# A change to a kernel

A Trainium2 kernel in raw Bass. Each change is traced through the code before it is run; then its result is given, and at the end why.

## The inputs

From the reference program:

~~~python
D_MODEL = 2048
BATCH = 1
SEQ = 256
DEPTH = 1
HEAD_DIM = 128
N_ATT_HEADS = 8
N_KV_GROUPS = 2
HEADS_PER_GROUP = N_ATT_HEADS // N_KV_GROUPS
ATT_WIDTH = N_ATT_HEADS * HEAD_DIM
KV_WIDTH = N_KV_GROUPS * HEAD_DIM
N_CONV_GROUPS = 8
CONV_WIDTH = N_CONV_GROUPS * HEAD_DIM
MIX_WIDTH = ATT_WIDTH + CONV_WIDTH
N_MIX_GROUPS = N_ATT_HEADS + N_CONV_GROUPS
N_BRANCH = 3
CMP_BLOCK = 32
CMP_STRIDE = 16
CMP_HIDDEN = 512
SLC_BLOCK = 64
N_SELECT = 16
WINDOW = 512
Q_BLOCK = 128
CONV_K = 3
PEER_HEADS = 8
N_KEYS = 128
N_EXPERTS = N_KEYS * N_KEYS
PEER_QDIM = 256
PEER_HALF = PEER_QDIM // 2
PEER_TOPK = 16
TOKEN_CHUNK = 128
ALPHA = (2.0 * DEPTH) ** 0.25
BETA = (8.0 * DEPTH) ** -0.25
LN_EPS = 1e-5
RMS_EPS = 1e-6
NEG_INF = -1e30
FORCE_BONUS = 1e4
SPLIT_SIZES = (ATT_WIDTH, KV_WIDTH, KV_WIDTH, KV_WIDTH, KV_WIDTH, KV_WIDTH, KV_WIDTH,
               N_ATT_HEADS * N_BRANCH, CONV_WIDTH, CONV_WIDTH, CONV_WIDTH)
IN_WIDTH = sum(SPLIT_SIZES)
def setup_inputs(seed: int = 0) -> dict:
    key = jax.random.key(seed)
    ks = jax.random.split(key, 24)
    L, D = DEPTH, D_MODEL
    nrm = lambda k, shape, sc: jax.random.normal(k, shape, jnp.float32) * sc
    col_scale = np.concatenate([
        np.ones(ATT_WIDTH), np.ones(KV_WIDTH), np.full(KV_WIDTH, BETA), np.ones(KV_WIDTH),
        np.full(KV_WIDTH, BETA), np.ones(KV_WIDTH), np.full(KV_WIDTH, BETA),
        np.ones(N_ATT_HEADS * N_BRANCH), np.full(CONV_WIDTH, BETA), np.ones(CONV_WIDTH),
        np.ones(CONV_WIDTH)]).astype(np.float32)
    return {
        'x': nrm(ks[0], (BATCH, SEQ, D), 1.0),
        'w_in': nrm(ks[1], (L, D, IN_WIDTH), D ** -0.5) * jnp.asarray(col_scale),
        'cmp_k_pos': nrm(ks[2], (L, CMP_BLOCK, HEAD_DIM), 0.1),
        'cmp_k_w1': nrm(ks[3], (L, CMP_BLOCK * HEAD_DIM, CMP_HIDDEN), (CMP_BLOCK * HEAD_DIM) ** -0.5),
        'cmp_k_b1': nrm(ks[4], (L, CMP_HIDDEN), 0.01),
        'cmp_k_w2': nrm(ks[5], (L, CMP_HIDDEN, HEAD_DIM), CMP_HIDDEN ** -0.5),
        'cmp_v_pos': nrm(ks[6], (L, CMP_BLOCK, HEAD_DIM), 0.1),
        'cmp_v_w1': nrm(ks[7], (L, CMP_BLOCK * HEAD_DIM, CMP_HIDDEN), (CMP_BLOCK * HEAD_DIM) ** -0.5),
        'cmp_v_b1': nrm(ks[8], (L, CMP_HIDDEN), 0.01),
        'cmp_v_w2': nrm(ks[9], (L, CMP_HIDDEN, HEAD_DIM), CMP_HIDDEN ** -0.5),
        'conv_w': nrm(ks[10], (L, CONV_K, CONV_WIDTH), 0.5),
        'head_norm_g': 1.0 + nrm(ks[11], (L, MIX_WIDTH), 0.02),
        'w_out': nrm(ks[12], (L, MIX_WIDTH, D), BETA * MIX_WIDTH ** -0.5),
        'ln1_g': 1.0 + nrm(ks[13], (L, D), 0.02),
        'ln1_b': nrm(ks[14], (L, D), 0.01),
        'w_query': nrm(ks[15], (L, D, PEER_HEADS * PEER_QDIM), D ** -0.5),
        'sub_keys': nrm(ks[16], (L, PEER_HEADS, 2, N_KEYS, PEER_HALF), PEER_HALF ** -0.5),
        'expert_u': nrm(ks[17], (L, N_EXPERTS, D), D ** -0.5),
        'expert_v': nrm(ks[18], (L, N_EXPERTS, D), BETA),
        'ln2_g': 1.0 + nrm(ks[19], (L, D), 0.02),
        'ln2_b': nrm(ks[20], (L, D), 0.01),
    }
def setup_inputs(seed=0):
    import zlib
    import numpy as np
    out = dict(_drawn_inputs(seed))
    spreads = {}
    factors = {'cmp_k_pos': 3.051, 'cmp_k_b1': 31.207, 'cmp_v_b1': 2.96, 'ln2_g': 8.508, 'ln2_b': 16.746}
    for name, (base, spread) in spreads.items():
        noise = np.random.default_rng([zlib.crc32(name.encode()), seed]).standard_normal(out[name].shape)
        drawn = base * np.exp(spread * noise) if base else spread * noise
        out[name] = __import__('jax').numpy.asarray(drawn.astype(out[name].dtype))
    for name, factor in factors.items():
        out[name] = (out[name] * factor).astype(out[name].dtype)
    return out
~~~

## The kernel

This version passes the check below. Parts that the changes do not touch are left out, as marked.

~~~python
import concourse.bass as bass
from concourse import mybir
F32 = mybir.dt.float32
# ... lines 4 to 9 stand in the diff
P = 128
D = 2048
SEQ = 256
KC = D // P
# ... lines 14 to 23 left out
NCMP = (SEQ - 32) // 16 + 1
CHID = 512
NKEY = 128
# ... lines 27 to 33 stand in the diff
V0_PICKS = TOPK * PH
PE_PICKS = V0_PICKS + TOPK
RD = 8
# ... lines 37 to 52 stand in the diff
JOBS = [(0, (0,)), (1, (0,)), (0, (1,)), (1, (1,))] + [(h, (0, 1)) for h in range(2, PH)]
QBANK = (4, 2)
# ... lines 55 to 72 left out
ORDER = item_table()
# ... lines 74 to 79 left out
def O(j, i):
    return ITEM["O", j, i]
def done(t):
    return T(t, 7) + 1
def chunk_end(n):
# ... lines 85 to 90 stand in the diff
    act_tiles = [i for i in range(TILES) if kind_of(i) in "KVQC"]
    dve_tiles = [i for i in range(TILES) if kind_of(i) in "cUB"]
    return ("acc_act", act_tiles.index(t) + 1) if t in act_tiles else ("acc_dve", dve_tiles.index(t) + 1)
TAP_AT = {7: ((8, 2), (8, 3), (8, 4)), 10: ((12, 0), (12, 2), (12, 3)), 17: ((19, 0), (19, 2), (19, 3)),
          20: ((21, 5), (21, 6), (21, 7))}
def build(nc, x, w_in, cmp_k_pos, cmp_k_w1, cmp_k_b1, cmp_k_w2, cmp_v_pos, cmp_v_w1, cmp_v_b1, cmp_v_w2,
# ... lines 97 to 104 left out
    base = (nc.sbuf_base + 511) // 512 * 512
    top = [base]
    def at(name, shape, dt, offset=None):
        n = 2 if dt is BF16 else 4
        for s in shape[1:]:
            n *= s
        if offset is None:
            offset, top[0] = top[0], top[0] + (n + 31) // 32 * 32
        assert offset + n <= nc.sbuf_usable_end, name
        return nc.alloc_sbuf_tensor_at(name, shape, dt, offset=offset)
    K = 1024
    o_act = top[0]
# ... lines 117 to 124 left out
    oc = o_ring + 16 * K
    top[0] = oc + 128 * K
    xh = at("xh", [P, 2, D], F32, oc + 16 * K)
# ... lines 128 to 179 left out
    w2 = at("w2", [P, 2, 4, HD], F32, oc + 58 * K)
    gw_hl = at("gw_hl", [P, KC, 64], F32R, oc + 48 * K)
    gw = at("gw", [P, KC, 24], F32, oc + 52 * K)
    g_raw = at("g_raw", [56, SEQ], F32, oc + 54 * K)
    hT = at("hT", [P, KC, HTW], F32, o_act)
    mixr = at("mixr", [P, KC, P], F32, o_act + 16 * K + 512)
# ... lines 186 to 191 stand in the diff
    rpos = [oc + 104 * K]
    def rtmp(name, shape, dt=F32):
# ... lines 194 to 213 left out
    eid = at("eid", [P, NU, TOPK], U32, o_lo)
    b_val = at("b_val", [P, NU, TOPK], F32, o_lo + 1 * K)
    b_id = at("b_id", [P, 2, NU, TOPK], F32, o_lo + 2 * K)
    u_dot = at("u_dot", [P, NU, TOPK], F32, o_lo + 4 * K)
    gate = at("gate", [P, NU, TOPK], F32, o_lo + 5 * K)
    n_max = at("n_max", [P, NU], F32, o_lo + 6 * K)
    g_sum = at("g_sum", [P, NU], F32, o_lo + 6 * K + 64)
    g_inv = at("g_inv", [P, NU], F32, o_lo + 6 * K + 128)
# ... lines 222 to 227 left out
    stT = at("stT", [2, 2, P], F32, o_lo + 11 * K)
    pickT = at("pickT", [P, 2, 3, P], F32, o_lo + 6 * K + 512)
# ... lines 230 to 245 stand in the diff
    ident = at("ident", [P, P], F32)
    ident_a = at("ident_a", [P, P], F32)
    iota_key = at("iota_key", [P, NKEY], F32)
    iota_row = at("iota_row", [P, FD], F32)
    iota16 = iota_key[:, 0:16]
# ... lines 251 to 258 left out
    psum_all = nc.alloc_psum_tensor("psum_all", [P, 8, 512], F32)
    bank = [psum_all[:, i, :] for i in range(8)]
    names = """s_ident s_const s_small s_cw2 s_skeys s_lnrow s_ln2row s_out
        tr_done tr_hi tr_lo params_T params_ok s_gw gw_hi_ok gw_ready gate_mm graw_ok gateT_mm gsum_ok gate_sig gates_ok
        blk_raw blk_hi_ok blk_ready hid_mm hraw_ok hsum_mm hid_ready hidT_mm hidT_ok cmp_mm cmp_ok
        hi_done lo_done slot_used acc_act acc_dve
        qk_done biased exps probs_ready pt_done pt_act pt_dve o_done y_att
        squared y_conv norm_mm rms_ok mixf_ready mix_hi_ok mix_ready
# ... lines 267 to 273 stand in the diff
    s_wh = [nc.alloc_semaphore(f"s_wh{i}") for i in range(4)]
    s_w1 = [nc.alloc_semaphore(f"s_w1_{i}") for i in range(5)]
# ... lines 276 to 281 stand in the diff
        n = 1
        for s in shape:
            n *= s
        names_ = "abc"[:len(shape)]
        if len(shape) == 1:
            return bank[i][:, 0:n]
        return bank[i][:, 0:n].rearrange("p (%s) -> p %s" % (" ".join(names_), " ".join(names_)),
                                         **dict(zip(names_, shape)))
    def raw_item(n):
        key = ORDER[n]
# ... lines 292 to 298 left out
        before = [m for m in range(n) if JOBS[m][0] % 2 == JOBS[n][0] % 2]
# ... lines 300 to 310 left out
    def _(sp):
        def load_x(q):
            sp.dma_start(xh[:, :, 512 * q:512 * q + 512], x_v[:, :, 512 * q:512 * q + 512]).then_inc(s_x[q], 16)
        def load_tile(n):
# ... lines 315 to 317 left out
            if n >= 4:
                sp.wait_ge(S["lo_done"], chunk_end(n - 4))
# ... lines 320 to 335 left out
        def load_wq(j, q):
            for n in range(2):
                sp.dma_start(wq_ring[j % 2][:, q, 2 * n:2 * n + 2, :],
                             wq_v[:, 4 * q + 2 * n:4 * q + 2 * n + 2, 512 * j:512 * j + 512]
                             ).then_inc((s_wa, s_wb)[j % 2][q], 16)
        for j in range(4):
            for r in range(4):
                sp.wait_ge(S["lo_done"], chunk_end(2 * TILES + 4 * j + r - 4))
                k = KORD[j][4 * r]
                for m in range(2):
                    sp.dma_start(wo_ring[:, r, 2 * m:2 * m + 2, :],
                                 wout_v[:, k + 2 * m:k + 2 * m + 2, 512 * j:512 * j + 512]).then_inc(s_w[r], 16)
                if j == 2:
                    sp.wait_ge(S["sk_mm"], 4)
# ... lines 350 to 371 stand in the diff
            sp.dma_start(row[:, :], src.partition_broadcast(P).rearrange("p a d -> p (a d)")
# ... lines 373 to 379 stand in the diff
            sp.dma_start(out_v[:, 1, 512 * q:512 * q + 512], xh[:, 1, 512 * q:512 * q + 512]).then_inc(S["s_out"], 16)
        sp.wait_ge(S["s_out"], 16 * 5)
    @block.gpsimd
    def _(pool):
        nc.gpsimd.memset(ident[:, :], 0.0)
        pool.drain()
        nc.gpsimd.affine_select(out=ident[:, :], in_=ident[:, :], compare_op=ALU.not_equal, fill=1.0,
                                base=0, pattern=[[-1, P]], channel_multiplier=1).then_inc(S["s_ident"], 1)
# ... lines 388 to 397 left out
        for dst, src in small:
            pool.dma_start(dst, src).then_inc(S["s_small"], 16)
# ... lines 400 to 408 left out
        nc.gpsimd.memset(kc_all[:, :, :], 0.0)
        for h in range(NH):
# ... lines 411 to 417 stand in the diff
        pool.drain()
        nc.gpsimd.tensor_scalar(distc[:, :, :], distc[:, :, :], -15.5, None, ALU.add)
        nc.gpsimd.affine_select(out=dist1[:, :], in_=dist1[:, :], compare_op=ALU.is_ge, fill=MASKED,
                                base=128, pattern=[[-1, 256]], channel_multiplier=1)
        nc.gpsimd.affine_select(out=dist0[:, :], in_=dist0[:, :], compare_op=ALU.is_ge, fill=MASKED,
                                base=0, pattern=[[-1, 128]], channel_multiplier=1)
        pool.drain()
        nc.gpsimd.affine_select(out=distc[:, :, :], in_=distc[:, :, :], compare_op=ALU.is_ge, fill=MASKED,
                                base=-31, pattern=[[128, 2], [-16, 16]], channel_multiplier=1)
        nc.gpsimd.affine_select(out=validc[:, :, :], in_=validc[:, :, :], compare_op=ALU.is_ge, fill=0.0,
                                base=-31, pattern=[[128, 2], [-16, 16]], channel_multiplier=1)
# ... lines 429 to 448 left out
        pool.wait_ge(S["slot_used"], done(21))
        pool.dma_start(skeys[:, :, :], sub_keys[0].rearrange("h c n d -> n (h c) d")).then_inc(S["s_skeys"], 16)
        def gather_u(n, k):
            m = TOPK * n + k
            if k == 0:
# ... lines 454 to 485 stand in the diff
                for k in range(EARLY_V):
                    gather_v(0, k)
        sent = TOPK * AHEAD
        for m in range(EARLY_V, TOPK * NU):
            while sent < min(TOPK * NU, TOPK * AHEAD + (m + 1) * 5 // 4):
# ... lines 491 to 498 left out
    def _(pe):
# ... lines 500 to 688 left out
        units = (4, 4, 6, 6, 8, 8, 8, 8)
# ... lines 690 to 790 left out
        def transpose_stats(t, b):
            pe.wait_ge(S["std_ok"], t + 1)
            pe.wait_ge(S["mean_ok"], t + 1)
            nc.tensor.transpose(bank[b][0:2, 0:P], st2[:, t, :], ident[:, :]).then_inc(S["st_mm"], 1)
# ... lines 795 to 805 left out
        pe.wait_ge(S["hT_act"], 2)
        transpose_row(1, 8, 12, 0)
        pe.wait_ge(S["hT_act"], 3)
        transpose_row(1, 12, 16, 1)
        pe.wait_ge(S["hT_act"], 4)
        transpose_stats(1, 0)
        pe.wait_ge(S["hT_act"], 5)
        for n in range(2, len(JOBS)):
            pe.wait_ge(S["qp_ok"], same_bank_before(n))
            pe.wait_ge(S["gb_ok"], gb_count(same_bank_before(n) - 1))
            for c in range(2):
                for k in range(KC):
                    query_mm(n, c, k)
                if c == 0 and n > 2:
                    scores_of(n - 1)
# ... lines 821 to 844 stand in the diff
                if f == FD - 1 and (t == 0 or q >= 2):
                    ins.then_inc(S[("t0_sum", "t1_sum")[t]], 1)
            if t and f < FD - RD:
                ins.then_inc(S["dense_used"], 1)
        def sums_back(t):
            src = (sum0, sum1)[t]
# ... lines 851 to 858 stand in the diff
                dense_rows(0, (m - 93) // 2)
            if m == V0_PICKS:
                for c in range(KC):
                    ins = nc.tensor.matmul(bank[4 + c // 4][:, P * (c % 4):P * (c % 4) + P], xh[:, 0, P * c:P * c + P],
# ... lines 863 to 868 stand in the diff
            if m >= V0_PICKS + 5:
                dense_rows(1, m - V0_PICKS - 5)
# ... lines 871 to 882 stand in the diff
                sums_back(0)
                sums_back(1)
            pe.wait_ge(s_d[f % RD], 16 * (f // RD + 1))
            dense_mm(0, f)
            dense_mm(1, f)
        pe.wait_ge(S["diag_ok"], 1)
        for m in range(SPLIT, TOPK * NU):
            if m == SPLIT + 6:
# ... lines 891 to 899 stand in the diff
            if m < TOPK * NU - 1:
                ins.then_inc(S["v_left"], 1)
    @block.scalar
    def _(act):
        at_item = [0]
        def hi_to(end):
            while at_item[0] < end:
                n = at_item[0]
                key = ORDER[n]
                if key[0] == "C":
                    if key[1] % 2 == 0:
                        act.wait_ge(s_w1[key[1] // 2 % 5], 16 * (key[1] // 10 + 1))
# ... lines 912 to 917 left out
                if n >= RING:
                    act.wait_ge(S["slot_used"], n - RING + 1)
                nc.scalar.activation(w_hi[:, n % RING, :], raw_item(n), ACT.Copy).then_inc(S["hi_done"], 1)
# ... lines 921 to 925 left out
        def tile_out(t, dst, src, scale=1.0):
            act.wait_ge(S["slot_used"], done(t))
            nc.scalar.activation(dst, src, ACT.Copy, scale=scale).then_inc(S["acc_act"], 1)
# ... lines 929 to 1123 left out
        def gb_out(n):
            b = JOBS[n][0] % 2
            act.wait_ge(S["gb_mm"], gb_count(n))
            nc.scalar.activation(gb[0:2, b, :].rearrange("p (c n) -> p c n", c=2),
                                 psum_all[0:2, QBANK[b]:QBANK[b] + 2, 384:512], ACT.Copy).then_inc(S["gb_ok"], 1)
        def score_out(n):
            h, ts = JOBS[n]
            act.wait_ge(S["score_mm"], n + 1)
            if h == 3:
                act.wait_ge(S["h1_ok"], 1)
            nc.scalar.activation(scores[:, 2 * h + ts[0]:2 * h + ts[-1] + 1, :, :],
                                 bview(SBANK[h % 2], 2, 2, NKEY)[:, ts[0]:ts[-1] + 1, :, :], ACT.Copy
                                 ).then_inc(S["score_ok"], 1)
# ... lines 1137 to 1142 left out
        def expo_gate(n):
            act.wait_ge(S["ids_ok"], n + 2)
            nc.scalar.activation(b_val[:, n, :], b_val[:, n, :], ACT.Exp, bias=n_max[:, n:n + 1],
                                 scale=lnrs[:, n // PH:n // PH + 1], accum_out=g_sum[:, n:n + 1]).then_inc(S["exp_ok"], 1)
        def gelu_unit(n):
            act.wait_ge(S["dots_done"], TOPK * (n + 1))
            nc.scalar.activation(u_dot[:, n, :], u_dot[:, n, :], ACT.Gelu_apprx_tanh).then_inc(S["gelu_ok"], 1)
        def scaled(m):
# ... lines 1151 to 1158 stand in the diff
            for q in range(4):
                ins = nc.scalar.activation((sum0, sum1)[t][:, 4 * q:4 * q + 4, :].rearrange("p c t -> p (c t)"),
                                           bank[(4, 0)[t] + q][:, :], ACT.Copy)
            ins.then_inc(S["part_ok"], 1)
# ... lines 1163 to 1173 left out
        for n in range(2, len(JOBS)):
            query_out(n)
# ... lines 1176 to 1212 stand in the diff
            if b % 2 == 0:
                if b == 0:
# ... lines 1215 to 1231 stand in the diff
                dense_out(0, (m - 93) // 2)
            if m == V0_PICKS - 1:
# ... lines 1234 to 1241 stand in the diff
            build_out(b)
            if b == NG_T - 4:
                sums_out(1)
        gelu_unit(15)
        act.wait_ge(S["coef_ok"], NU)
        act.wait_ge(S["dense_used"], SUM0_AT + 1)
# ... lines 1248 to 1253 left out
    def _(dve):
        V = nc.vector
# ... lines 1256 to 1267 left out
        def blocks(kv):
            dve.wait_ge(S["slot_used"], done(kv))
            for g in range(NG):
                for hh in range(2):
                    src = bank[kv][:, 256 * g + 16 * hh:256 * g + 16 * hh + 240].rearrange("p (n s) -> p s n", s=16)
# ... lines 1273 to 1547 left out
        def ids(n):
# ... lines 1549 to 1589 left out
            for a in range(2):
                V.tensor_tensor(eq[:, a, :, :], eq[:, a, :, :],
                                t_idf[:, a, :].unsqueeze(1).to_broadcast([P, TOPK, 16]), ALU.mult)
            dve.drain()
            V.tensor_reduce(b_id[:, :, n, :], eq[:, :, :, :], AX.X, ALU.add)
            dve.drain()
            new = slice(0 if n else 8, TOPK)
            V.scalar_tensor_tensor(eid[:, n, new], b_id[:, 0, n, new], float(NKEY), b_id[:, 1, n, new], ALU.mult, ALU.add
# ... lines 1598 to 1640 stand in the diff
            dve.drain()
            V.bn_aggr(l2mv[:, t, :], l2st[:, t, :, :])
# ... lines 1643 to 1652 left out
        for n in range(NU):
            for k in range(TOPK):
# ... lines 1655 to 1657 left out
                if (n, k) == (0, 1):
                    dve.wait_ge(S["t1_mm"], 4)
# ... lines 1660 to 1663 left out
                if (n, k) == (0, 8):
                    inverse_std(1)
                    dve.wait_ge(S["yt_mm"], 9)
                    for half in range(2):
                        token_major(1, half)
                    dve.drain().then_inc(S["h1_ok"], 1)
# ... lines 1670 to 1681 stand in the diff
            if m == PE_PICKS + TOPK:
                gates_of(NU - 1)
            if m == TOPK * NU - 10:
                for q in range(4):
                    dve.wait_ge(S["t0_sum"], q + 1)
                    V.bn_stats(l2st[:, 0, q, :], bank[4 + q][:, :])
                stats_of(0)
            if m == TOPK * NU - 8:
# ... lines 1690 to 1694 left out
                V.scalar_tensor_tensor(y0[:, :], y0[:, :], l2rs[:, 0:1], ln2b_sb[:, :], ALU.mult, ALU.add
                                       ).then_inc(S["final_ok"], 1)
            if m == TOPK * NU - 3:
                dve.wait_ge(S["t1_sum"], 2)
# ... lines 1699 to 1704 left out
        for q in (2, 3, 0, 1):
            if q < 2:
                dve.wait_ge(S["t1_left"], q + 1)
# ... lines 1708 to 1736 left out
~~~

## The check

Each version is built for the chip and then run in the instruction-level simulator with its race detector on. The run must end, and the outputs must be finite and agree with the reference within bounds. A version can fail by a data race, a semaphore race, a deadlock, NaN or inf, wrong values, a read of memory that it has not written, or a refusal by the build. The simulator fills memory that was never written with NaN and refuses most reads of bytes that still belong to an earlier tile.

## Change 1, to the kernel above

~~~diff
--- before.py
+++ after.py
@@ -4,6 +4,7 @@
 F32R = mybir.dt.float32r
 BF16 = mybir.dt.bfloat16
 U32 = mybir.dt.uint32
+I32 = mybir.dt.int32
 ALU = mybir.AluOpType
 ACT = mybir.ActivationFunctionType
 AX = mybir.AxisListType
@@ -27,7 +28,12 @@
 TOPK = 16
 NU = 16
 RU = 8
+RU_X = 6
+U_WIDE = 126
 RV = 7
+RV_X = 6
+V_WIDE = 90
+RX = 2
 AHEAD = 4
 EARLY_V = 4
 PH = 8
@@ -37,16 +43,20 @@
 SPLIT = TOPK * NU - 12
 HALF = D // 2
 FD = 40
-FA = 24
+FX = 16
+FG = FD - FX
 ROWS = (NKEY - FD) * NKEY
+ROWS_X = (NKEY - FX) * NKEY
+X_FIRST = 24
+LATE_AT = 112
 SUM0_AT = 8
 G_TOK = 8
 NG_T = P // G_TOK
-PICKS = (P, P - 2 * TOPK)
 IDS_AT = {(0, 4): 1, (8, 9): 10, (9, 1): 11, (9, 9): 12, (10, 1): 13, (10, 9): 14, (11, 1): 15}
 IDS_AT.update({(n, 1): n + 1 for n in range(1, 9)})
 UNIT_AT = {(64 * (n - 3) + 4) // 5 + 4: n for n in range(4, 13)}
 HOT0_AT = {178 + 5 * b // 2: b for b in range(NG_T)}
+WEIGH0_AT = {max(HOT0_AT) + 2 + i: NG_T - 2 + i for i in range(2)}
 HOT1_AT = {14 * TOPK + 5 + 3 * b // 2: b for b in range(NG_T)}
 HTW = SEQ + 2
 TCOL = (slice(0, P), slice(P + 2, SEQ + 2))
@@ -85,6 +95,17 @@
     return T(n // 2, 4 * (n % 2) + 3) + 1 if n < 2 * TILES else O((n - 2 * TILES) // 4, 4 * (n % 4) + 3) + 1
 def chunk_loads(n):
     return n // 4 + (n % 4 >= 2)
+def key_of(f):
+    return NKEY - FX + f if f < FX else NKEY - FD + f - FX
+def ring(m, first, wide, at):
+    if m < at:
+        return m % first, m // first + 1
+    slot = m % wide
+    return slot, (m - at) // wide + 1 + (at // first if slot < first else 0)
+def u_ring(m):
+    return ring(m, RU_X, RU, U_WIDE)
+def v_ring(m):
+    return ring(m, RV_X, RV, V_WIDE)
 def kind_of(t):
     return ("c", "c", "K", "V", "Q", "Q", "C", "U", "B", "C", "U", "B", "K", "V", "Q", "Q", "C", "U", "B", "C", "U", "B")[t]
 def evicted(t):
@@ -186,6 +207,11 @@
     skeys = at("skeys", [P, 16, P], F32, oc + 64 * K)
     ln_g = at("ln_g", [P, D], F32, oc + 118 * K)
     ln_b = at("ln_b", [P, D], F32, oc + 56 * K)
+    hT2 = at("hT2", [P, KC, SEQ], F32, o_act)
+    kept = at("kept", [P, TOPK], I32, o_act + 16 * K + 128)
+    wide = at("wide", [P, TOPK], F32, o_act + 16 * K + 192)
+    w_late = at("w_late", [P, 2, TOPK], F32, o_act + 16 * K + 256)
+    uT = at("uT", [P, 2, 4, P], F32, oc + 48 * K)
     wo_ring = at("wo_ring", [P, 4, 4, 512], F32, o_ring)
     wq_ring = [at(f"wq_ring{i}", [P, 4, 4, 512], F32, (oc + 64 * K, oc + 32 * K)[i]) for i in range(2)]
     scores = at("scores", [P, 16, 2, NKEY], F32, oc + 112 * K)
@@ -230,16 +256,18 @@
     hot1 = at("hot1", [P, 2, G_TOK, FD], F32, o_lo + 9 * K + 512)
     hot2 = at("hot2", [P, 2, G_TOK, NKEY], F32, o_act + 8 * K)
     dense0 = at("dense0", [P, FD, P], F32, oc + 96 * K)
-    dense1 = [at("dense1a", [P, FA, P], F32, oc + 116 * K), at("dense1b", [P, FD - FA, P], F32, oc + 16 * K)]
+    dense1x = at("dense1x", [P, FX, P], F32, oc + 56 * K)
+    dense1g = at("dense1g", [P, FG, P], F32, oc + 116 * K)
     y0 = at("y0", [P, D], F32, oc + 96 * K)
     skT = at("skT", [P, 16, P], F32, oc + 96 * K)
     o_u = o_act + 16 * K + 512
     u_home = [o_u + 16 * K, o_u + 24 * K] + [o_ring + 8 * K * i for i in range(4)] + [o_u, o_u + 8 * K]
     v_home = [oc + 64 * K + 8 * K * i for i in range(4)] + [oc + 32 * K, oc + 40 * K, o_act]
     u_slot = [at(f"u_slot{i}", [P, D], F32, u_home[i]) for i in range(RU)]
+    x_slot = [at(f"x_slot{i}", [P, D], F32, o_u + 8 * K * i) for i in range(RX)]
     v_slot = [at(f"v_slot{i}", [P, D], F32, v_home[i]) for i in range(RV)]
-    diag = at("diag", [P, TOPK, P], F32, oc + 56 * K)
-    sum0 = at("sum0", [P, KC, P], F32, oc + 56 * K)
+    diag = at("diag", [P, TOPK, P], F32, oc + 16 * K)
+    sum0 = at("sum0", [P, KC, P], F32, oc + 16 * K)
     sum1 = at("sum1", [P, KC, P], F32, oc + 48 * K)
     ln2g_sb = at("ln2g_sb", [P, D], F32, oc + 48 * K)
     ln2b_sb = at("ln2b_sb", [P, D], F32, o_act + 8 * K)
@@ -267,7 +295,7 @@
         row3_ok var_ok std_ok mean_ok st_mm stT_ok yt_mm hT_act hT_dve h1_ok t1_mm s_lnb
         sk_mm sk_ok wq_used q_mm qp_ok gb_mm gb_ok score_mm score_ok
         ids_ok exp_ok dots_done gelu_ok coef_ok diag_ok v_used v_dve eps2_ok var2_ok std2_ok
-        t0_part part_ok v_scaled v_left pick_mm pick_ok hot_ok key_ok dense_mm dense_ok dense_used t0_sum t1_sum t1_left final_ok""".split()
+        ut_mm ut_ok xs_mm xa_ok weigh_ok t0_part part_ok v_scaled v_left pick_mm pick_ok hot_ok key_ok dense_mm dense_ok dense_used t0_sum t1_sum t1_left final_ok""".split()
     S = {n: nc.alloc_semaphore(n) for n in names}
     s_w = [nc.alloc_semaphore(f"s_w{i}") for i in range(4)]
     s_x = [nc.alloc_semaphore(f"s_x{i}") for i in range(4)]
@@ -276,6 +304,7 @@
     s_wa = [nc.alloc_semaphore(f"s_wa{i}") for i in range(4)]
     s_wb = [nc.alloc_semaphore(f"s_wb{i}") for i in range(4)]
     s_u = [nc.alloc_semaphore(f"s_u{i}") for i in range(RU)]
+    s_xu = [nc.alloc_semaphore(f"s_xu{i}") for i in range(RX)]
     s_v = [nc.alloc_semaphore(f"s_v{i}") for i in range(RV)]
     s_d = [nc.alloc_semaphore(f"s_d{i}") for i in range(RD)]
     def bview(i, *shape):
@@ -350,22 +379,33 @@
                     sp.wait_ge(S["y_conv"], 4)
                     sp.wait_ge(S["norm_mm"], 8)
                     load_wq(0, r)
+        def load_x_block(i):
+            first = NKEY * key_of(i)
+            sp.dma_start(x_slot[i % RX][:, :], expert_u[0][first:first + NKEY, :]).then_inc(s_xu[i % RX], 16)
+        sp.wait_ge(S["slot_used"], O(3, 7) + 1)
+        load_wq(1, 0)
+        load_wq(1, 2)
         sp.wait_ge(S["slot_used"], N_ITEMS)
         sp.dma_start(ln_b[:, :], ln1_b.partition_broadcast(P).rearrange("p a d -> p (a d)")).then_inc(S["s_lnb"], 16)
-        for q in range(3):
-            load_wq(1, q)
+        load_wq(1, 1)
+        sp.wait_ge(S["t1_mm"], 4)
+        for i in range(RX):
+            load_x_block(i)
         sp.wait_ge(S["h1_ok"], 1)
         load_wq(1, 3)
         for j in range(2, 4):
             for q in range(4):
                 sp.wait_ge(S["wq_used"], 4 * (j - 2) + q + 1)
                 load_wq(j, q)
+        for i in range(RX, FX):
+            sp.wait_ge(S["ut_mm"], 4 * (i - RX + 1))
+            load_x_block(i)
         for f in range(FD):
             if f < RD:
                 sp.wait_ge(S["dots_done"], TOPK * NU - RU + f + 1)
             else:
                 sp.wait_ge(S["dense_used"], f - RD + 1)
-            first = ROWS + NKEY * f
+            first = NKEY * key_of(f)
             sp.dma_start(u_slot[f % RD][:, :], expert_v[0][first:first + NKEY, :]).then_inc(s_d[f % RD], 16)
         sp.wait_ge(S["dots_done"], TOPK * NU)
         for row, src in ((ln2g_sb, ln2_g), (ln2b_sb, ln2_b)):
@@ -373,7 +413,7 @@
                          ).then_inc(S["s_ln2row"], 16)
         sp.wait_ge(S["final_ok"], 1)
         last = TOPK * NU - 1
-        sp.wait_ge(s_v[last % RV], 16 * (last // RV + 1))
+        sp.wait_ge(s_v[v_ring(last)[0]], 16 * v_ring(last)[1])
         sp.dma_start(out_v[:, 0, :], y0[:, :]).then_inc(S["s_out"], 16)
         for q in range(4):
             sp.wait_ge(S["final_ok"], q + 2)
@@ -411,7 +451,8 @@
             nc.gpsimd.memset(nslope[:, h:h + 1], -SLOPES[h])
         kw = dict(allow_small_or_imprecise_dtypes=True)
         nc.gpsimd.iota(iota_key[:, :], [[1, NKEY]], base=0, channel_multiplier=0, **kw)
-        nc.gpsimd.iota(iota_row[:, :], [[1, FD]], base=NKEY - FD, channel_multiplier=0, **kw)
+        nc.gpsimd.iota(iota_row[:, 0:FX], [[1, FX]], base=NKEY - FX, channel_multiplier=0, **kw)
+        nc.gpsimd.iota(iota_row[:, FX:FD], [[1, FG]], base=NKEY - FD, channel_multiplier=0, **kw)
         nc.gpsimd.iota(dist1[:, :], [[-1, 256]], base=128, channel_multiplier=1, **kw)
         nc.gpsimd.iota(dist0[:, :], [[-1, 128]], base=0, channel_multiplier=1, **kw)
         nc.gpsimd.iota(distc[:, :, :], [[128, 2], [-16, 16]], base=0, channel_multiplier=1, **kw)
@@ -454,32 +495,38 @@
                 pool.wait_ge(S["ids_ok"], n + 2 if n else 1)
             if m == 8:
                 pool.wait_ge(S["ids_ok"], 2)
-            if 2 <= m <= 6:
-                pool.wait_ge(S["t1_mm"], min(m - 1, 4))
-            if m >= RU:
+            if 2 <= m <= 5:
+                pool.wait_ge(S["t1_mm"], m - 1)
+            if m == U_WIDE:
+                pool.wait_ge(S["ut_mm"], 4 * FX)
+            if RU_X <= m < U_WIDE:
+                pool.wait_ge(S["dots_done"], m - RU_X + 1)
+            elif m >= U_WIDE + RU - RU_X:
                 pool.wait_ge(S["dots_done"], m - RU + 1)
-            nc.gpsimd.indirect_dma_start(out=u_slot[m % RU][:, :], out_offset=None, in_=expert_u[0],
-                                         in_offset=bass.IndirectOffsetOnAxis(ap=eid[:, n, k:k + 1], axis=0)
-                                         ).then_inc(s_u[m % RU], 16)
+            slot = u_ring(m)[0]
+            nc.gpsimd.indirect_dma_start(out=u_slot[slot][:, :], out_offset=None, in_=expert_u[0],
+                                         in_offset=bass.IndirectOffsetOnAxis(ap=eid[:, n, k:k + 1], axis=0),
+                                         bounds_check=ROWS_X - 1, oob_is_err=False).then_inc(s_u[slot], 16)
         def gather_v(n, k):
             m = TOPK * n + k
             if m == 0:
                 pool.wait_ge(S["wq_used"], 12)
             if m == EARLY_V:
                 pool.wait_ge(S["wq_used"], 16)
-            if RV <= m < PE_PICKS + RV:
+            if m == V_WIDE:
+                pool.wait_ge(S["xs_mm"], FX)
+            if RV_X <= m < V_WIDE:
+                pool.wait_ge(S["v_used"], m - RV_X + 1)
+            elif V_WIDE + RV - RV_X <= m < PE_PICKS + RV:
                 pool.wait_ge(S["v_used"], m - RV + 1)
             if m >= PE_PICKS + RV:
                 pool.wait_ge(S["v_dve"], m - RV - PE_PICKS + 1)
                 if m - RV >= SPLIT:
                     pool.wait_ge(S["v_left"], m - RV - SPLIT + 1)
             src = bass.IndirectOffsetOnAxis(ap=eid[:, n, k:k + 1], axis=0)
-            if n < NU - 2:
-                nc.gpsimd.indirect_dma_start(out=v_slot[m % RV][:, :], out_offset=None, in_=expert_v[0], in_offset=src,
-                                             bounds_check=ROWS - 1, oob_is_err=False).then_inc(s_v[m % RV], 16)
-            else:
-                nc.gpsimd.indirect_dma_start(out=v_slot[m % RV][:, :], out_offset=None, in_=expert_v[0], in_offset=src
-                                             ).then_inc(s_v[m % RV], 16)
+            slot, bound = v_ring(m)[0], ROWS if n < NU - 2 else ROWS_X
+            nc.gpsimd.indirect_dma_start(out=v_slot[slot][:, :], out_offset=None, in_=expert_v[0], in_offset=src,
+                                         bounds_check=bound - 1, oob_is_err=False).then_inc(s_v[slot], 16)
         for m in range(TOPK * AHEAD):
             gather_u(m // TOPK, m % TOPK)
             if m == TOPK * AHEAD - 9:
@@ -821,24 +868,27 @@
         scores_of(len(JOBS) - 1)
         def pick_transposes(t):
             pe.wait_ge(S["coef_ok"], (PH, NU - 2)[t])
-            n = PICKS[t]
-            units = slice(PH * t, PH * t + n // TOPK)
+            units = slice(PH * t, PH * t + PH)
             for i, src in enumerate((b_id[:, 0, units, :], b_id[:, 1, units, :], b_val[:, units, :])):
-                ins = nc.tensor.transpose(bank[(2, 6)[t]][0:n, P * i:P * i + P], src.rearrange("p n k -> p (n k)"), ident[:, :])
+                ins = nc.tensor.transpose(bank[(2, 6)[t]][:, P * i:P * i + P], src.rearrange("p n k -> p (n k)"), ident[:, :])
             ins.then_inc(S["pick_mm"], 1)
         def dense_rows(t, b):
-            g, n = NG_T * t + b, PICKS[t]
+            g = NG_T * t + b
             pe.wait_ge(S["hot_ok"], g + 1)
             if t and b % 2:
                 pe.wait_ge(S["key_ok"], (b + 1) // 2)
             if g >= 2:
                 pe.wait_ge(S["dense_ok"], g - 1)
+                pe.wait_ge(S["weigh_ok"], g - 1)
             for i in range(G_TOK):
-                ins = nc.tensor.matmul(bank[4 * t + g % 2][:, FD * i:FD * i + FD], hot2[0:n, g % 2, i, :], hot1[0:n, g % 2, i, :],
+                ins = nc.tensor.matmul(bank[4 * t + g % 2][:, FD * i:FD * i + FD], hot2[:, g % 2, i, :], hot1[:, g % 2, i, :],
                                        start=True, stop=True, skip_group_check=True)
             ins.then_inc(S["dense_mm"], 1)
         def dense_mm(t, f):
-            src = dense0[:, f, :] if t == 0 else dense1[f >= FA][:, f - FA * (f >= FA), :]
+            if t == 0:
+                src = dense0[:, f, :]
+            else:
+                src = dense1x[:, f, :] if f < FX else dense1g[:, f - FX, :]
             for q in range(4):
                 ins = nc.tensor.matmul(bank[(4 if t == 0 else 0) + q][:, :], src, u_slot[f % RD][:, 512 * q:512 * q + 512],
                                        start=(f == 0), stop=(f == FD - 1 and (t == 0 or q >= 2)))
@@ -851,8 +901,47 @@
             for c in range(KC):
                 nc.tensor.matmul(bank[(4, 0)[t] + c // 4][:, P * (c % 4):P * (c % 4) + P], src[:, c, :], ident[:, :],
                                  is_transpose=True, start=False, stop=False, skip_group_check=True)
+        def h_transposes(i):
+            t, c0 = divmod(4 * i, KC)
+            if i >= 2:
+                pe.wait_ge(S["hT_act"], 5 + i - 1)
+            for c in range(4):
+                ins = nc.tensor.transpose(bank[i % 2][:, P * c:P * c + P], xh[:, t, P * (c0 + c):P * (c0 + c) + P], ident[:, :])
+            ins.then_inc(S["yt_mm"], 1)
+        def u_transposes(j):
+            i, g = divmod(j, 4)
+            if g == 0:
+                pe.wait_ge(s_xu[i % RX], 16 * (i // RX + 1))
+            if j >= 2:
+                pe.wait_ge(S["ut_ok"], j - 1)
+            for c in range(4):
+                ins = nc.tensor.transpose(bank[j % 2][:, P * c:P * c + P],
+                                          x_slot[i % RX][:, 512 * g + P * c:512 * g + P * c + P], ident[:, :])
+            ins.then_inc(S["ut_mm"], 1)
+        def u_dots(j):
+            i, g = divmod(j, 4)
+            pe.wait_ge(S["ut_ok"], j + 1)
+            if g == 0 and i:
+                pe.wait_ge(S["xa_ok"], i)
+            for c in range(4):
+                ins = nc.tensor.matmul(bank[2][:, 0:SEQ], uT[:, j % 2, c, :], hT2[:, 4 * g + c, :],
+                                       start=(g == 0 and c == 0), stop=(g == 3 and c == 3))
+            if g == 3:
+                ins.then_inc(S["xs_mm"], 1)
+        pe.wait_ge(S["h1_ok"], 1)
+        pe.wait_ge(S["score_ok"], len(JOBS))
+        for i in range(2 * KC // 4):
+            h_transposes(i)
+        pe.wait_ge(S["hT_act"], 5 + 2 * KC // 4)
+        for j in range(X_FIRST):
+            u_transposes(j)
+            if j:
+                u_dots(j - 1)
         for m in range(PE_PICKS):
             n, k = divmod(m, TOPK)
+            j = X_FIRST + m
+            if j < 4 * FX:
+                u_transposes(j)
             if m == 80:
                 pick_transposes(0)
             if m % 2 and 93 <= m < 93 + 2 * NG_T:
@@ -863,6 +952,7 @@
                                            ident_a[:, :], start=False, stop=True, skip_group_check=True)
                 ins.then_inc(S["t0_part"], 1)
                 pe.wait_ge(S["dense_ok"], NG_T)
+                pe.wait_ge(S["weigh_ok"], NG_T)
             if m == V0_PICKS + 2:
                 pe.wait_ge(S["part_ok"], 1)
                 pick_transposes(1)
@@ -871,12 +961,15 @@
             pe.wait_ge(S["v_scaled"], m + 1)
             for c in range(KC):
                 ins = nc.tensor.matmul(bank[(4 if n < PH else 0) + c // 4][:, P * (c % 4):P * (c % 4) + P],
-                                       v_slot[m % RV][:, P * c:P * c + P], ident[:, :], is_transpose=True,
+                                       v_slot[v_ring(m)[0]][:, P * c:P * c + P], ident[:, :], is_transpose=True,
                                        start=(m in (0, V0_PICKS) and c % 4 == 0), stop=False, skip_group_check=True)
             ins.then_inc(S["v_used"], 1)
+            if j <= 4 * FX:
+                u_dots(j - 1)
         for b in range(TOPK - 5, NG_T):
             dense_rows(1, b)
         pe.wait_ge(S["dense_ok"], 2 * NG_T)
+        pe.wait_ge(S["weigh_ok"], 2 * NG_T)
         pe.wait_ge(S["part_ok"], 2)
         for f in range(FD):
             if f == SUM0_AT:
@@ -891,9 +984,10 @@
                 pe.wait_ge(S["v_dve"], SPLIT - PE_PICKS)
                 for q in range(2):
                     nc.tensor.matmul(bank[q][:, :], ident[:, :], xh[:, 1, 512 * q:512 * q + 512], start=False, stop=False)
-            pe.wait_ge(s_v[m % RV], 16 * (m // RV + 1))
+            slot, uses = v_ring(m)
+            pe.wait_ge(s_v[slot], 16 * uses)
             for q in range(2):
-                ins = nc.tensor.matmul(bank[q][:, :], diag[:, m % TOPK, :], v_slot[m % RV][:, 512 * q:512 * q + 512],
+                ins = nc.tensor.matmul(bank[q][:, :], diag[:, m % TOPK, :], v_slot[slot][:, 512 * q:512 * q + 512],
                                        start=False, stop=(m == TOPK * NU - 1))
                 if m == TOPK * NU - 1:
                     ins.then_inc(S["t1_left"], 1)
@@ -1151,8 +1245,9 @@
             n, k = divmod(m, TOPK)
             if k == 0:
                 act.wait_ge(S["coef_ok"], n + 1)
-            act.wait_ge(s_v[m % RV], 16 * (m // RV + 1))
-            nc.scalar.activation(v_slot[m % RV][:, :], v_slot[m % RV][:, :], ACT.Copy, scale=gate[:, n, k:k + 1]
+            slot, uses = v_ring(m)
+            act.wait_ge(s_v[slot], 16 * uses)
+            nc.scalar.activation(v_slot[slot][:, :], v_slot[slot][:, :], ACT.Copy, scale=gate[:, n, k:k + 1]
                                  ).then_inc(S["v_scaled"], 1)
         def sums_out(t):
             act.wait_ge(*((S["t0_part"], 1), (S["v_used"], PE_PICKS))[t])
@@ -1176,37 +1271,31 @@
             if 0 in JOBS[n][1]:
                 gb_out(n)
             score_out(n)
-            if n in (5, 7, 8):
-                expo_gate((5, 7, 8).index(n))
-                gelu_unit((5, 7, 8).index(n))
+            if n in (5, 7):
+                expo_gate((5, 7).index(n))
+                gelu_unit((5, 7).index(n))
         def picks_out(t):
             act.wait_ge(S["pick_mm"], t + 1)
-            n = PICKS[t]
             if t:
-                nc.scalar.activation(pickT[0:n, 0, 1, :], bank[6][0:n, P:2 * P], ACT.Copy, scale=-1.0)
-            nc.scalar.activation(pickT[0:n, t, :, :].rearrange("p a t -> p (a t)"), bank[(2, 6)[t]][0:n, 0:3 * P], ACT.Copy
+                nc.scalar.activation(pickT[:, 0, 1, :], bank[6][:, P:2 * P], ACT.Copy, scale=-1.0)
+            nc.scalar.activation(pickT[:, t, :, :].rearrange("p a t -> p (a t)"), bank[(2, 6)[t]][:, 0:3 * P], ACT.Copy
                                  ).then_inc(S["pick_ok"], 1)
         def key_rows(b):
-            g, n = NG_T + b, PICKS[1]
+            g = NG_T + b
             act.wait_ge(S["dense_mm"], g - 1)
             for i in range(G_TOK):
-                nc.scalar.activation(hot2[0:n, g % 2, i, :], iota_key[0:n, :], ACT.Abs,
-                                     bias=pickT[0:n, 0, 1, G_TOK * b + i:G_TOK * b + i + 1])
+                nc.scalar.activation(hot2[:, g % 2, i, :], iota_key[:, :], ACT.Abs,
+                                     bias=pickT[:, 0, 1, G_TOK * b + i:G_TOK * b + i + 1])
             act.drain()
-            nc.scalar.activation(hot2[0:n, g % 2, :, :], hot2[0:n, g % 2, :, :], ACT.Relu, bias=iota_key[0:n, 1:2], scale=-1.0
+            nc.scalar.activation(hot2[:, g % 2, :, :], hot2[:, g % 2, :, :], ACT.Relu, bias=iota_key[:, 1:2], scale=-1.0
                                  ).then_inc(S["key_ok"], 1)
         def dense_out(t, b):
             g = NG_T * t + b
             act.wait_ge(S["dense_mm"], g + 1)
             cols = slice(G_TOK * b, G_TOK * b + G_TOK)
             src = bview(4 * t + g % 2, G_TOK, FD).rearrange("p t f -> p f t")
-            if t == 0:
-                nc.scalar.activation(dense0[:, :, cols], src, ACT.Copy
-                                     ).then_inc(S["dense_ok"], 1)
-            else:
-                nc.scalar.activation(dense1[0][:, :, cols], src[:, 0:FA, :], ACT.Copy)
-                nc.scalar.activation(dense1[1][:, :, cols], src[:, FA:FD, :], ACT.Copy
-                                     ).then_inc(S["dense_ok"], 1)
+            nc.scalar.activation((dense0[:, FX:FD, cols], dense1g[:, :, cols])[t], src[:, FX:FD, :], ACT.Copy
+                                 ).then_inc(S["dense_ok"], 1)
         def build_out(b):
             if b == 8:
                 gelu_unit(14)
@@ -1215,17 +1304,44 @@
                     act.drain()
                 key_rows(b + 1)
             dense_out(1, b)
+        def h_out(i):
+            t, c0 = divmod(4 * i, KC)
+            act.wait_ge(S["yt_mm"], 9 + i + 1)
+            nc.scalar.activation(hT2[:, c0:c0 + 4, P * t:P * t + P], bview(i % 2, 4, P), ACT.Copy).then_inc(S["hT_act"], 1)
+        def u_out(j):
+            act.wait_ge(S["ut_mm"], j + 1)
+            nc.scalar.activation(uT[:, j % 2, :, :], bview(j % 2, 4, P), ACT.Copy).then_inc(S["ut_ok"], 1)
+        def u_gelu(i):
+            act.wait_ge(S["xs_mm"], i + 1)
+            nc.scalar.activation(dense0[:, i, :], bank[2][:, 0:P], ACT.Gelu_apprx_tanh)
+            nc.scalar.activation(dense1x[:, i, :], bank[2][:, P:SEQ], ACT.Gelu_apprx_tanh).then_inc(S["xa_ok"], 1)
+        def u_step(j):
+            if j < 4 * FX:
+                u_out(j)
+            if j > 4 and j % 4 == 1 and j <= 4 * FX + 1:
+                u_gelu(j // 4 - 1)
         def unit(n):
-            expo_gate(n)
+            if n < 12:
+                expo_gate(n)
             gelu_unit(n)
         act.wait_ge(S["eps2_ok"], 1)
+        for i in range(2 * KC // 4):
+            h_out(i)
+        for j in range(X_FIRST):
+            u_step(j)
+            if j == 5:
+                unit(2)
         unit(3)
         for m in range(PE_PICKS):
             if m in UNIT_AT:
                 unit(UNIT_AT[m])
+            if m == LATE_AT:
+                for n in range(12, NU):
+                    expo_gate(n)
             if m == V0_PICKS + 1:
                 unit(13)
             scaled(m)
+            u_step(X_FIRST + m)
             if m == 80:
                 picks_out(0)
             if m % 2 and 93 <= m < 93 + 2 * NG_T:
@@ -1234,8 +1350,6 @@
                 sums_out(0)
             if m == V0_PICKS + 2:
                 picks_out(1)
-                expo_gate(14)
-                expo_gate(15)
             if m >= V0_PICKS + 5:
                 build_out(m - V0_PICKS - 5)
         for b in range(TOPK - 5, NG_T):
@@ -1598,43 +1712,80 @@
                                    ).then_inc(S["ids_ok"], 1)
         def dot(n, k):
             m = TOPK * n + k
-            dve.wait_ge(s_u[m % RU], 16 * (m // RU + 1))
-            V.scalar_tensor_tensor(u_slot[m % RU][:, :], u_slot[m % RU][:, :], 1.0, xh[:, n // PH, :], ALU.mult, ALU.mult,
+            slot, uses = u_ring(m)
+            dve.wait_ge(s_u[slot], 16 * uses)
+            V.scalar_tensor_tensor(u_slot[slot][:, :], u_slot[slot][:, :], 1.0, xh[:, n // PH, :], ALU.mult, ALU.mult,
                                    accum_out=u_dot[:, n, k:k + 1]).then_inc(S["dots_done"], 1)
+        def late_weights():
+            for n in range(NU - 2, NU):
+                i = n - NU + 2
+                dve.wait_ge(S["exp_ok"], n + 1)
+                V.reciprocal(g_inv[:, n:n + 1], g_sum[:, n:n + 1])
+                dve.drain()
+                V.tensor_scalar(w_late[:, i, :], b_val[:, n, :], g_inv[:, n:n + 1], None, ALU.mult)
+                dve.drain()
+                V.scalar_tensor_tensor(b_val[:, n, :], b_id[:, 0, n, :], float(NKEY - FX), w_late[:, i, :], ALU.is_ge, ALU.mult)
+            dve.drain()
         def gates_of(n):
-            dve.wait_ge(S["exp_ok"], n + 1)
-            V.reciprocal(g_inv[:, n:n + 1], g_sum[:, n:n + 1])
+            if n < NU - 2:
+                dve.wait_ge(S["exp_ok"], n + 1)
+                V.reciprocal(g_inv[:, n:n + 1], g_sum[:, n:n + 1])
+            V.tensor_scalar(kept[:, :], b_id[:, 0, n, :], float(NKEY - FX), -1.0, ALU.is_lt, ALU.mult)
             dve.wait_ge(S["gelu_ok"], n + 1)
             dve.drain()
-            V.scalar_tensor_tensor(b_val[:, n, :], u_dot[:, n, :], g_inv[:, n:n + 1], b_val[:, n, :], ALU.mult, ALU.mult)
-            dve.drain()
-            V.scalar_tensor_tensor(gate[:, n, :], b_id[:, 0, n, :], float(NKEY - FD) if n < NU - 2 else float(NKEY),
-                                   b_val[:, n, :], ALU.is_lt, ALU.mult).then_inc(S["coef_ok"], 1)
+            if n < NU - 2:
+                V.tensor_scalar(b_val[:, n, :], b_val[:, n, :], g_inv[:, n:n + 1], None, ALU.mult)
+                dve.drain()
+                V.tensor_tensor(gate[:, n, :], u_dot[:, n, :], b_val[:, n, :], ALU.mult)
+                V.scalar_tensor_tensor(wide[:, :], b_id[:, 0, n, :], float(NKEY - FX), b_val[:, n, :], ALU.is_ge, ALU.mult)
+                dve.drain()
+                V.tensor_tensor(gate[:, n, :].bitcast(I32), gate[:, n, :].bitcast(I32), kept[:, :], ALU.bitwise_and)
+                dve.drain()
+                V.tensor_tensor(b_val[:, n, :], gate[:, n, :], wide[:, :], ALU.add)
+                dve.drain()
+                V.scalar_tensor_tensor(gate[:, n, :], b_id[:, 0, n, :], float(NKEY - FD), gate[:, n, :], ALU.is_lt, ALU.mult)
+            else:
+                V.tensor_tensor(gate[:, n, :], u_dot[:, n, :], w_late[:, n - NU + 2, :], ALU.mult)
+                dve.drain()
+                V.tensor_tensor(gate[:, n, :].bitcast(I32), gate[:, n, :].bitcast(I32), kept[:, :], ALU.bitwise_and)
+            dve.drain().then_inc(S["coef_ok"], 1)
         def hot_rows(t, b):
-            g, n = NG_T * t + b, PICKS[t]
+            g = NG_T * t + b
             cols = slice(G_TOK * b, G_TOK * b + G_TOK)
             if b == 0:
                 dve.wait_ge(S["pick_ok"], t + 1)
             if g >= 2:
                 dve.wait_ge(S["dense_mm"], g - 1)
-            row, key, coef = (pickT[0:n, t, i, cols].unsqueeze(2) for i in range(3))
-            V.tensor_tensor(hot1[0:n, g % 2, :, :], iota_row[0:n, :].unsqueeze(1).to_broadcast([n, G_TOK, FD]),
-                            row.to_broadcast([n, G_TOK, FD]), ALU.is_equal)
+            row, key, coef = (pickT[:, t, i, cols].unsqueeze(2) for i in range(3))
+            V.tensor_tensor(hot1[:, g % 2, :, :], iota_row[:, :].unsqueeze(1).to_broadcast([P, G_TOK, FD]),
+                            row.to_broadcast([P, G_TOK, FD]), ALU.is_equal)
             if t == 0 or b % 2 == 0:
-                V.tensor_tensor(hot2[0:n, g % 2, :, :], iota_key[0:n, :].unsqueeze(1).to_broadcast([n, G_TOK, NKEY]),
-                                key.to_broadcast([n, G_TOK, NKEY]), ALU.is_equal)
-            dve.drain()
-            V.tensor_tensor(hot1[0:n, g % 2, :, :], hot1[0:n, g % 2, :, :], coef.to_broadcast([n, G_TOK, FD]), ALU.mult
+                V.tensor_tensor(hot2[:, g % 2, :, :], iota_key[:, :].unsqueeze(1).to_broadcast([P, G_TOK, NKEY]),
+                                key.to_broadcast([P, G_TOK, NKEY]), ALU.is_equal)
+            dve.drain()
+            V.tensor_tensor(hot1[:, g % 2, :, :], hot1[:, g % 2, :, :], coef.to_broadcast([P, G_TOK, FD]), ALU.mult
                             ).then_inc(S["hot_ok"], 1)
+            if b >= 2:
+                weigh(t, b - 2)
+        def weigh(t, b):
+            g = NG_T * t + b
+            if g == 0:
+                dve.wait_ge(S["xa_ok"], FX)
+            dve.wait_ge(S["dense_mm"], g + 1)
+            cols = (dense0[:, 0:FX, G_TOK * b:G_TOK * b + G_TOK], dense1x[:, :, G_TOK * b:G_TOK * b + G_TOK])[t]
+            src = bview(4 * t + g % 2, G_TOK, FD).rearrange("p t f -> p f t")
+            V.tensor_tensor(cols, src[:, 0:FX, :], cols, ALU.mult).then_inc(S["weigh_ok"], 1)
         def add_row(m):
             n, k = divmod(m, TOPK)
-            dve.wait_ge(s_v[m % RV], 16 * (m // RV + 1))
-            V.scalar_tensor_tensor(xh[:, 1, :], v_slot[m % RV][:, :], gate[:, n, k:k + 1], xh[:, 1, :], ALU.mult, ALU.add)
+            slot, uses = v_ring(m)
+            dve.wait_ge(s_v[slot], 16 * uses)
+            V.scalar_tensor_tensor(xh[:, 1, :], v_slot[slot][:, :], gate[:, n, k:k + 1], xh[:, 1, :], ALU.mult, ALU.add)
             dve.drain().then_inc(S["v_dve"], 1)
         def add_right(m):
             n, k = divmod(m, TOPK)
-            dve.wait_ge(s_v[m % RV], 16 * (m // RV + 1))
-            V.scalar_tensor_tensor(xh[:, 1, HALF:D], v_slot[m % RV][:, HALF:D], gate[:, n, k:k + 1], xh[:, 1, HALF:D],
+            slot, uses = v_ring(m)
+            dve.wait_ge(s_v[slot], 16 * uses)
+            V.scalar_tensor_tensor(xh[:, 1, HALF:D], v_slot[slot][:, HALF:D], gate[:, n, k:k + 1], xh[:, 1, HALF:D],
                                    ALU.mult, ALU.add)
             dve.drain().then_inc(S["v_dve"], 1)
         def stats_of(t):
@@ -1670,12 +1821,18 @@
                 if n and k == (10 if n < NU - 2 else 2):
                     gates_of(n - 1)
                 m = TOPK * n + k
+                if (n, k) == (13, 12):
+                    late_weights()
                 if m in HOT0_AT:
                     hot_rows(0, HOT0_AT[m])
+                if m in WEIGH0_AT:
+                    weigh(0, WEIGH0_AT[m])
                 if m in HOT1_AT:
                     hot_rows(1, HOT1_AT[m])
         for b in range(len(HOT1_AT), NG_T):
             hot_rows(1, b)
+        for b in (NG_T - 2, NG_T - 1):
+            weigh(1, b)
         V.tensor_scalar(xh[:, 1, :], xh[:, 1, :], ALPHA, None, ALU.mult)
         dve.drain()
         for m in range(PE_PICKS, TOPK * NU):
~~~

### Trace

**Step 1, the hunks in order.**
- Constants: six-wide u and v rings widening at `U_WIDE = 126` and `V_WIDE = 90`; `FX = 16` rows computed densely; `PICKS` goes.
- `key_of`, `ring`, `u_ring`, `v_ring`: slot and use count per pick.
- Memory: `hT2`, `kept`, `wide`, `w_late`, `uT`, `x_slot`, `dense1x`, `dense1g`; `diag` and `sum0` move to oc+16K.
- Semaphores: `ut_mm`, `ut_ok`, `xs_mm`, `xa_ok`, `weigh_ok`, `s_xu`.
- SP: `wq_ring[1]` order, x-block loads, `key_of(f)`.
- Pool: `iota_row` in two parts, bounds and new waits on gathers.
- PE: `h_transposes`, `u_transposes` (banks 0, 1), `u_dots` (bank 2), waits on `weigh_ok`.
- ACT: `h_out`, `u_out`, `u_gelu`, split `dense_out`, exps of units 12 to 15 at m=112.
- DVE: `late_weights`, new `gates_of`, `weigh`.

**Step 2, the rings.** For v: m=89 gives slot 5, use 15. m=90 gives 90%7=6, use 1. m=91 gives slot 0, use 0+1+15=16; its earlier user is 84, and the gather waits `v_used` 85. m=96 reuses slot 5 and waits 90. m=255: slot 3, 165//7+1+15=39; direct count is 15 uses below 90 and 24 above, 39. For u: m=126 and 127 take slots 6 and 7; m=128 takes slot 0, last used by 120, and waits `dots_done` 121. Dense loads wait 249+f, the user of slot f being 248+f. Counts and reuse agree.

**Step 3, the shared homes.** `x_slot` 0 and 1 are o_u and o_u+8K, the bytes of `u_slot` 6 and 7. Pool waits `ut_mm` 64 at m=126, after every x-block read. SP's first loads wait `t1_mm` 4, the condition formerly on the gather into slot 6. Reloads of block i wait `4 * (i - RX + 1)`: i=2 waits 4, block 0 fully read; i=15 waits 56, block 13 read.
`hT2` covers o_act to +16K. `hT` ends at 16*258*4 = 16512 bytes, +16K+128, exactly where `kept` begins; `w_late` ends at +16K+384, below o_u. `h_out` runs after PE has waited `score_ok` for all jobs, so `hT` has been read. `v_slot` 6 at o_act waits `xs_mm` 16. `hot2` at +8K is first written at DVE m=178 after `pick_ok`, whose PE transposes at m=80 follow `u_dots(63)` at m=40.

**Step 4, does `sum0` at oc+16K hit live `xh`?** `xh[:, 0]` is oc+16K to 24K, so yes by address. Its last PE read is the m=128 matmul, whose `t0_part` increment `sums_out(0)` waits on. DVE's dots on it end at 128; ACT has already passed `unit(12)` at m=120, which waits `dots_done` 208. `diag` follows ACT's wait on `dense_used` 9, and `sums_back(0)` precedes f=8 on PE. Token 1 is outside this range. No overlap in time.
`dense0` rows 0 to 15 are oc+96K to 104K, over `skT`, spent after the scores and below `rpos` at 104K. `dense1x` and `uT` lie over `wq_ring[1]`, also spent then.

**Step 5, the x pipeline.** PE issues T0, T1, D0, T2, D1. T(j) waits `ut_ok` j-1, so `u_out(j-2)` has emptied its bank. `u_out(j)` waits `ut_mm` j+1; T(j) comes after D(j-2), and the Trainium skill's TensorE page says matmuls complete in program order, so `uT[j % 2]` is free. D4 waits `xa_ok` 1; ACT supplies it in `u_step(5)`, needing T5 and D3, both before D4. At m=1, D24 waits `xa_ok` 6, supplied by `u_step(25)`. At the end, D63 falls at m=40 and `u_gelu(15)` at `u_step(65)`, m=41. Bank 2 is next written at m=80, behind `v_scaled` increments that ACT issues after that gelu. The product has experts on partitions and tokens on columns.

**Step 6, can the new waits deadlock?** Pool holds at u126 for `ut_mm` 64, PE m=39. u126 is sent before v50, since 64+51*5//4=127; v0 to v49 are already issued. v90 needs PE m=40. ACT at m=112 needs `ids_ok` 17, from DVE m=177; DVE's last prior need is gelu 9, ACT m=81. DVE m=217 and 218 need `dense_mm` 15 and 16, PE m=121 and 123; v122 follows u216, which needs 210 dots. `late_weights` at m=220 needs ACT past 112. `pick_transposes(1)` needs `coef_ok` 14 at DVE m=226, six picks later. `hot_rows` gives `hot_ok` before `weigh(t, b - 2)`, whose `dense_mm` level it has already awaited. No cycle appears.

**Step 7, skipped u rows.** An out-of-range gather leaves old bytes, and `u_dot` is then junk, perhaps NaN. Does it escape? `kept` is -1 or 0 as int32, and `bitwise_and` clears the junk bits before any use of `gate`; the DVE page describes raw-bit ops passing bits exactly. For n<14, `b_val` becomes gelu times weight below row 112 and bare weight above; `gate` keeps rows below 88. `dense_out` takes f 16 to 39, `weigh` multiplies f 0 to 15 by the gelu. For units 14 and 15, `gate` keeps rows below 112 and `b_val` rows from 112. Each pick is counted once. Each dependent DVE pair has a drain between.

**Step 8, `weigh` against `dense_out`.** Both wait `dense_mm` g+1 and read the same bank, columns split at FX. Nothing orders ACT's read against DVE's. The PSUM page says two engines on one bank and quadrant collide on hardware, reads included. Destinations are disjoint, and both are read-only on PSUM; PE rewrites only after `dense_ok` and `weigh_ok` g-1. Whether the race detector counts a pair of reads is not shown. This stays open.

**Step 9, unseen parts.** `load_wq(1, 0)` and `(1, 2)` now start at `O(3,7)+1`; the tenants of oc+32K and part of oc+48K stand in omitted lines. The `yt_mm` base of 9 matches the visible DVE wait. `weigh` has one PSUM input, and every new operand starts at partition 0.

**Step 10, forecast.** Counts, reuse, arithmetic and progress all close. The riskiest access is the paired read in `weigh`; its data is protected by `pe.wait_ge(S["weigh_ok"], g - 1)`, leaving only a read-read bank conflict, next to the earlier weight loads. A pass is expected, with a race as the main alternative.

Verdict before the run: it passes the check (chance of passing: 69 in 100).

### Result

The version failed with a data race.

~~~text
PsumBankConflict: PSUM bank conflict (core 0): DVE READ(psum_all) and the earlier Activation READ(psum_all) both use PSUM bank 0, partitions 0-31, and nothing orders them: the earlier instruction is Activation instruction #704 and engine DVE is only synchronized with Activation instructions through #702.
Prior Instruction I-12019 : ACT Activation wait:S[dense_mm]>=1 out=[dt.float32@dense0_144_set+2048:[[5120, 128], [128, 24], [1, 8]]] in=[dt.float32@psum_all_set+16:[[4096, 128], [1, 24], [40, 8]], 0, 1, 0] func=ActivationFunctionType.Copy  update:S[dense_ok]++1
Current Instruction I-14549 : DVE TensorTensor wait:S[dense_mm]>=1 out=[dt.float32@dense0_144_set:[[5120, 128], [128, 16], [1, 8]]] in=[dt.float32@psum_all_set:[[4096, 128], [1, 16], [40, 8]], dt.float32@dense0_144_set:[[5120, 128], [128, 16], [1, 8]]] op=AluOpType.mult  update:S[weigh_ok]++1
~~~

## Trying a fix

Step 8 left this open: with `g` 0, DVE's `weigh` and Activation's `dense_out` both wait only `dense_mm` 1 and read bank 0. `weigh` must also await `dense_ok` g + 1. One wait there covers both tokens; the reverse order would make ACT wait on a later DVE place.

~~~diff
--- before.py
+++ after.py
@@ -1773,4 +1773,5 @@
                 dve.wait_ge(S["xa_ok"], FX)
             dve.wait_ge(S["dense_mm"], g + 1)
+            dve.wait_ge(S["dense_ok"], g + 1)
             cols = (dense0[:, 0:FX, G_TOK * b:G_TOK * b + G_TOK], dense1x[:, :, G_TOK * b:G_TOK * b + G_TOK])[t]
             src = bview(4 * t + g % 2, G_TOK, FD).rearrange("p t f -> p f t")
~~~

Each `weigh` now follows the ACT read of its group, and PE reuses the bank only after `weigh_ok`. The added risk is a cycle: at DVE m=218 the wait needs ACT m=123, whose gather needs 211 dots, and ACT's `unit(12)` needs 208; both are done. For token 1, `gelu_unit(14)` needs 240 dots before DVE m=244. No cycle appears; a hidden second fault in shared memory remains the main doubt. Chance of passing: 71 in 100.

The patched version passed the check.

The run confirms that `dve.wait_ge(S["dense_ok"], g + 1)` lets the check pass, with no cycle; the patched version was not run on a chip. The cause's "both wait only `dense_mm` 1" is false for DVE: at `g` 0 `weigh` also waits `xa_ok` 16, an earlier event. The patch cures the fault and gives up the overlap of the two reads. A `weigh_ok` wait in `dense_out`, the other place, was not tried and would close a cycle for token 1: `dense_out(1, 7)` would wait for `weigh(1, 7)`, which DVE issues at m=242 after `gates_of(14)`; that waits `gelu_ok` 15, which ACT gives only later, in `build_out(8)`.

## Why change 1 failed

The Trainium skill's PSUM page decides it: two engines on one bank × quadrant collide, "reads against reads included", disjoint columns too. Before the change `dense_out` alone read these banks at this stage, so no second reader needed ordering.

A chip would be harmed if the two overlap in time: the page measured ScalarE-read with VectorE-read raising `PSUM_COLLISION`, status 1004, and mostly wrong data. This kernel on a chip: not run.

The trace in hindsight. Step 8 left open "Whether the race detector counts a pair of reads is not shown." The run settles that it does, and the page that the step cites already counts reads, so the unordered pair was decisive. Step 10 then called the data "protected by `pe.wait_ge(S["weigh_ok"], g - 1)`"; that line orders PE's rewrite after DVE and says nothing between ACT and DVE.

The ring counts in step 2 hold on recount. Step 6 miscounts one wait: u216 waits for `dots_done` 216 - 8 + 1 = 209, not 210, which leaves its conclusion standing. The added wait in the patched version closed no cycle either. The trace ranked a race as the main alternative but gave a pass 69.

To carry over. When a change lets a second engine access a PSUM bank and quadrant, check that a wait orders it against the first: accesses that nothing orders are a conflict even on disjoint columns and even if both only read.
